# A change to a kernel

A Trainium2 kernel in raw Bass. Each change is traced through the code before it is run; then its result is given, and at the end why.

## The inputs

From the reference program:

~~~python
D_MODEL = 1024
BATCH = 1
SEQ = 1024
DEPTH = 2
DEC_BATCH = 8
DEC_SEQ = 8
PAST_LEN = 1024
PAGE_SIZE = 128
N_SB_LAYERS = (DEPTH + 1) // 2
N_RET_LAYERS = DEPTH // 2
H_A = 8
HD_A = 64
W_A = H_A * HD_A
SB_BIAS_INIT = -6.0
H_B = 4
DK_B = 128
DV_B = 128
F_B = H_B * DK_B
W_B = H_B * DV_B
H_C = 4
DK_C = 256
DV_C = 512
QK_C = H_C * DK_C
W_C = H_C * DV_C
W_EVEN_IN = 4 * W_A + 2 * F_B + 2 * W_B
W_EVEN_MIX = W_A + W_B
W_ODD_IN = 2 * QK_C + 2 * W_C
SPLITS_EVEN = (W_A, 2 * W_A, 3 * W_A, 4 * W_A, 4 * W_A + F_B, 4 * W_A + 2 * F_B, 4 * W_A + 2 * F_B + W_B)
SPLITS_ODD = (QK_C, 2 * QK_C, 2 * QK_C + W_C)
Q_BLOCK = 128
HGRN_CHUNK = 64
RET_CHUNK = 128
ROPE_BASE = 10000.0
NORM_EPS = 1e-6
kernel_name = 'stickbreak_hgrn2_retention_decoder_step'
_drawn_inputs = setup_inputs
def setup_inputs(seed: int = 0) -> dict:
    key = jax.random.key(seed)
    ks = jax.random.split(key, 17)
    f32 = jnp.float32
    n_pages = PAST_LEN // PAGE_SIZE
    n_used = DEC_BATCH * n_pages
    n_pool = (5 * n_used + 3) // 4
    nrm = jax.random.normal
    x_prompt = nrm(ks[0], (BATCH, SEQ, D_MODEL), f32)
    x_sample = nrm(ks[1], (DEC_BATCH, DEC_SEQ, D_MODEL), f32)
    cache_k = nrm(ks[2], (N_SB_LAYERS, n_pool, PAGE_SIZE, H_A, HD_A), f32)
    cache_v = nrm(ks[3], (N_SB_LAYERS, n_pool, PAGE_SIZE, H_A, HD_A), f32)
    page_table = jax.random.permutation(ks[4], n_pool)[:n_used].reshape(DEC_BATCH, n_pages).astype(jnp.int32)
    state_hgrn = 0.5 * nrm(ks[5], (N_SB_LAYERS, DEC_BATCH, H_B, DK_B, DV_B), f32)
    state_ret = 0.5 * nrm(ks[6], (N_RET_LAYERS, DEC_BATCH, H_C, DK_C, DV_C), f32)
    norm_g = 1.0 + 0.1 * nrm(ks[7], (DEPTH, D_MODEL), f32)
    w_in_even = nrm(ks[8], (N_SB_LAYERS, D_MODEL, W_EVEN_IN), f32) * D_MODEL ** -0.5
    w_out_even = nrm(ks[9], (N_SB_LAYERS, W_EVEN_MIX, D_MODEL), f32) * W_EVEN_MIX ** -0.5
    q_norm_g = 1.0 + 0.1 * nrm(ks[10], (N_SB_LAYERS, HD_A), f32)
    k_norm_g = 1.0 + 0.1 * nrm(ks[11], (N_SB_LAYERS, HD_A), f32)
    sb_logit_bias = SB_BIAS_INIT + 0.1 * nrm(ks[16], (N_SB_LAYERS, H_A), f32)
    hgrn_lower_bounds = 0.5 * nrm(ks[12], (N_SB_LAYERS + 1, F_B), f32)
    hgrn_out_norm_g = 1.0 + 0.1 * nrm(ks[13], (N_SB_LAYERS, DV_B), f32)
    w_in_odd = nrm(ks[14], (N_RET_LAYERS, D_MODEL, W_ODD_IN), f32) * D_MODEL ** -0.5
    w_out_odd = nrm(ks[15], (N_RET_LAYERS, W_C, D_MODEL), f32) * W_C ** -0.5
    return {'x_prompt': x_prompt, 'x_sample': x_sample, 'cache_k': cache_k, 'cache_v': cache_v,
            'page_table': page_table, 'state_hgrn': state_hgrn, 'state_ret': state_ret,
            'norm_g': norm_g, 'w_in_even': w_in_even, 'w_out_even': w_out_even,
            'q_norm_g': q_norm_g, 'k_norm_g': k_norm_g, 'sb_logit_bias': sb_logit_bias,
            'hgrn_lower_bounds': hgrn_lower_bounds,
            'hgrn_out_norm_g': hgrn_out_norm_g, 'w_in_odd': w_in_odd, 'w_out_odd': w_out_odd}
def setup_inputs(seed=0):
    import zlib
    import numpy as np
    out = dict(_drawn_inputs(seed))
    spreads = {}
    factors = {'q_norm_g': 64.0, 'sb_logit_bias': 64.0, 'cache_k': 8.0, 'cache_v': 8.0}
    for name, (base, spread) in spreads.items():
        noise = np.random.default_rng([zlib.crc32(name.encode()), seed]).standard_normal(out[name].shape)
        drawn = base * np.exp(spread * noise) if base else spread * noise
        out[name] = __import__('jax').numpy.asarray(drawn.astype(out[name].dtype))
    for name, factor in factors.items():
        out[name] = (out[name] * factor).astype(out[name].dtype)
    return out
~~~

## The kernel

This version passes the check below. Parts that the changes do not touch are left out, as marked.

~~~python
from contextlib import ExitStack, contextmanager
import numpy as np
import concourse.bass as bass
from concourse import mybir
F32 = mybir.dt.float32
F32R = mybir.dt.float32r
I32 = mybir.dt.int32
ACT = mybir.ActivationFunctionType
ALU = mybir.AluOpType
AX_X = mybir.AxisListType.X
P = 128
D = 1024
KD = D // P
TP = 1024
NS, LS = 8, 8
TS = NS * LS
T = TP + TS
NT = TP // P + 1
HA, DA = 8, 64
# ... lines 20 to 22 left out
HC, DK, DV = 4, 256, 512
WC = HC * DV
PAGE = 128
NPAGE = 8
# ... lines 27 to 31 left out
WBLK = 256
# ... lines 33 to 43 left out
def by_head(x):
    full = x.rearrange("f t -> (f t)")
    nr = x.shape[0] // (HC * P)
    prompt = full[0:x.shape[0] * TP].rearrange("(h p c r t) -> h p c r t", p=P, h=HC, r=nr, t=P)
    sample = full[x.shape[0] * TP:].rearrange("(p h r t) -> h p r t", p=P, h=HC, r=nr)
    return prompt, sample
def rows_of(t):
    return P if t < NT - 1 else TS
UNITS = {"norm": NT, "copy": NT, "silu_tm": NT, "silu": 12, "plain": 12, "rotary": 12}
BY_VECTOR = ("norm", "copy", "rotary")
BY_TOKEN = ("norm", "copy", "silu_tm")
NSLOT = 4
NBANK = 6
NSTAGE = 3
def project_in(nc, tag, x_of, gain_dram, weight, segments, consts, qk_gain_dram=None):
    with nc.cleanup_on_exit(), ExitStack() as ctx:
        sb = lambda n, s, d=F32: ctx.enter_context(nc.sbuf_tensor(f"{tag}_{n}", s, d))
        sem = lambda n: nc.alloc_semaphore(f"{tag}_{n}")
# ... lines 62 to 68 stand in the diff
        square = sb("square", [P, D])
        ssum = sb("ssum", [P, NT])
        std = sb("std", [P, NT])
        rstd = sb("rstd", [P, NT])
        gain = sb("gain", [P, KD])
        h_f = sb("h_f", [P, 2, 4, P])
        ident = sb("ident", [P, P])
        eps = sb("eps", [P, 1])
        raw = sb("raw", [P, 2, KD // 2, WBLK])
        w_hi = sb("w_hi", [P, NSLOT, KD, WBLK], F32R)
        w_lo = sb("w_lo", [P, NSLOT, KD, WBLK], F32R)
        stage_tm = sb("stage_tm", [P, NSTAGE, 2 * WBLK])
        if even:
            stage_fm = sb("stage_fm", [P, 2, T])
            qk_gain = sb("qk_gain", [P, 2, DA])
            head_sq = sb("head_sq", [P, 2, 2 * WBLK])
# ... lines 85 to 87 left out
            head_n = sb("head_n", [P, 2, 2 * WBLK])
        else:
            stage_rot = sb("stage_rot", [P, 2, 2, T])
            cos = sb("cos", [P, T])
            sin = sb("sin", [P, T])
# ... lines 93 to 95 left out
        sumsq_done, std_done, rstd_done, xn_done = sem("sumsq"), sem("std"), sem("rstd"), sem("xn")
        turned, gained, hi_done, lo_done = sem("turned"), sem("gained"), sem("hi"), sem("lo")
# ... lines 98 to 104 stand in the diff
        left_fm = [sem("left_fm0"), sem("left_fm1")]
        eps_set = sem("eps_set")
# ... lines 107 to 112 left out
        def starts():
            at = dict(pair=0, unit=0, tm=0, fm=0, norm=0, staged=0)
            for kind, n, place in segments:
# ... lines 116 to 118 left out
                at["tm"] += n * UNITS[kind] * (kind in BY_TOKEN)
# ... lines 120 to 155 left out
        def _(pool):
            pool.sem_inc(w_used, 2)
            with pool.Fori(0, NBLK // NSLOT) as turn_of_slots:
                for slot in range(NSLOT):
                    if slot % 2 == 0:
                        pool.wait_ge(w_used, 2 * turn_of_slots + slot // 2 + 2)
                    for half in range(2):
                        r = raw[:, half, :, :]
                        hi = w_hi[:, slot, half * 4:half * 4 + 4, :]
                        lo = w_lo[:, slot, half * 4:half * 4 + 4, :]
                        pool.wait_ge(raw_in[half], 16 * NSLOT * turn_of_slots + 16 * slot + 16)
                        pool.sem_inc(w_at_hand, 1)
                        nc.gpsimd.tensor_copy(hi, r).then_inc(w_hi_done, 1)
                        pool.wait_ge(w_hi_done, 2 * NSLOT * turn_of_slots + 2 * slot + half + 1)
                        nc.gpsimd.tensor_tensor(lo, r, hi.bitcast(F32), ALU.subtract).then_inc(w_split, 1)
        @block.tensor
        def _(pe):
# ... lines 173 to 182 left out
            def product(out, pairs, opens_pair):
                for j, (stationary, moving) in enumerate(pairs):
# ... lines 185 to 187 left out
                return mm.then_inc(full, 1)
            def parts(h, w):
                return ((h[0], w[0]), (h[0], w[1]), (h[1], w[0]))
            def tiles_of(kind, j):
                if kind in BY_TOKEN:
# ... lines 193 to 195 left out
            def unit(kind, at, it, sub, u):
                pe.wait_ge(free, it * UNITS[kind] + (at["unit"] + u + 1))
# ... lines 198 to 208 stand in the diff
                    g0, gn = GROUPS[g]
                    out = of[:, 0:gn]
                    cols = slice(f * P, f * P + P)
                    ops = [(w, h) for c in range(KD)
                           for h, w in parts((h_hi[:, c, g0:g0 + gn], h_lo[:, c, g0:g0 + gn]),
                                             (w_hi[:, 2 * pair + s, c, cols], w_lo[:, 2 * pair + s, c, cols]))]
                product(out, ops, u == 0)
            pe.sem_inc(free, NBANK)
# ... lines 217 to 220 left out
            early_units = UNITS[first] if first in BY_TOKEN else UNITS[first] // 2
            for t in range(NT):
                transpose_tile(t)
                while early < min(NBANK, early_units) and tiles_of(first, early) <= t - 1:
                    if early == 0:
                        pe.wait_ge(w_split, 4 if first in BY_TOKEN else 2)
# ... lines 227 to 233 stand in the diff
                    pe.wait_ge(free, at["unit"] + NBANK)
                was_by_vector = kind in BY_VECTOR
                with two_by_two(pe, n) as pairs:
                    for it, sub in pairs:
                        for u in range(UNITS[kind]):
                            if kind in BY_TOKEN:
# ... lines 240 to 243 left out
                            if at["pair"] or sub or u >= early:
                                unit(kind, at, it, sub, u)
        @block.scalar
        def _(act):
            for i in range(NSTAGE):
                act.sem_inc(left_tm[i], 16)
            for i in range(2):
                act.sem_inc(left_fm[i], 16)
            def cast_hi(t, k):
                r = rows_of(t)
                act.wait_ge(gained, 2 * t + k + 1)
                nc.scalar.copy(h_hi[:, 4 * k:4 * k + 4, t * P:t * P + r], h_f[:, k, :, 0:r]).then_inc(hi_done, 1)
            def act_unit(kind, place, at, it, sub, u):
                j = u % 6
                r = rows_of(u) if kind in BY_TOKEN else P
                src = bank[(at["unit"] + sub * UNITS[kind] + u) % NBANK]
# ... lines 260 to 269 stand in the diff
                    nc.scalar.activation(head_std[0:r, two, :], head_ss[0:r, two, :], ACT.Sqrt,
                                         bias=eps[0:r, :], scale=1.0 / DA).then_inc(head_std_done, 1)
                    act.wait_ge(staged, it * UNITS[kind] + (at["staged"] + u + 1) + 1)
# ... lines 273 to 279 stand in the diff
                if kind in BY_TOKEN:
                    for s in range(2):
                        act.dma_start(place(u, it * 2 * WBLK + s * WBLK),
                                      stage_tm[0:r, slot, s * WBLK:(s + 1) * WBLK]).then_inc(left_tm[slot], 16)
                s = u // 6
                if kind in ("silu", "plain"):
# ... lines 286 to 289 left out
                    act.wait_ge(full, this)
                    if g == 0:
                        act.wait_ge(left_fm[slot], it * 32 + 16 * ((at["fm"] + row) // 2) + 16)
                    nc.scalar.activation(stage_fm[:, slot, g0:g0 + gn], src[:, 0:gn],
                                         ACT.Silu if kind == "silu" else ACT.Copy).then_inc(free, 1)
                    if g == 2:
                        act.wait_ge(free, this + NBANK)
                        act.dma_start(place(it * 4 + row), stage_fm[:, slot, :]).then_inc(left_fm[slot], 16)
                if kind == "rotary" and j == 5:
# ... lines 299 to 305 left out
                    act.dma_start(sample[head], stage_rot[:, s, :, TP:T]).then_inc(left_fm[s], 16)
# ... lines 307 to 320 left out
            for kind, n, place, at in starts():
                with two_by_two(act, n) as pairs:
                    for it, sub in pairs:
                        for u in range(UNITS[kind]):
                            act_unit(kind, place, at, it, sub, u)
            tm = sum(n * UNITS[k] for k, n, _ in segments if k in BY_TOKEN)
            fm = sum(n * {"silu": 4, "plain": 4, "rotary": 2}.get(k, 0) for k, n, _ in segments)
            for i in range(NSTAGE):
                act.wait_ge(left_tm[i], 32 * (tm // NSTAGE) + 16)
            for i in range(2):
                act.wait_ge(left_fm[i], (16 if even else 48) * (fm // 2) + 16)
        @block.vector
        def _(dve):
            nc.vector.memset(eps[:], EPS).then_inc(eps_set, 1)
            dve.sem_inc(head_ss_done, 2)
            dve.sem_inc(staged, 1)
            def gain_and_split(t):
                r = rows_of(t)
                for k in range(2):
                    dve.wait_ge(turned, 2 * t + k + 1)
                    if t >= 1:
                        dve.wait_ge(lo_done, 2 * t + k - 1)
                        dve.wait_ge(hi_done, 2 * t + k - 1)
                    dve.tensor_tensor(h_f[:, k, :, 0:r], turn[k][:, :, 0:r],
                                      gain[:, 4 * k:4 * k + 4].unsqueeze(2).to_broadcast([P, 4, r]), ALU.mult).then_inc(gained, 1)
                for k in range(2):
                    hi = h_hi[:, 4 * k:4 * k + 4, t * P:t * P + r]
# ... lines 348 to 353 stand in the diff
                r = rows_of(u) if kind in BY_TOKEN else P
                src = bank[(at["unit"] + sub * UNITS[kind] + u) % NBANK]
# ... lines 356 to 361 stand in the diff
                    dve.wait_ge(head_sq_done, nth)
                    dve.tensor_reduce(head_ss[0:r, two, :], heads(head_sq[0:r, two, :]), AX_X, ALU.add).then_inc(head_ss_done, 1)
# ... lines 364 to 366 left out
                    dve.tensor_tensor(heads(head_n[0:r, two, :]), heads(src[0:r, :]),
                                      head_rstd[0:r, two, :].unsqueeze(2).to_broadcast([r, HA, DA]), ALU.mult).then_inc(free, 1)
                    dve.wait_ge(free, this + NBANK)
# ... lines 370 to 372 left out
                elif kind == "copy":
                    dve.wait_ge(full, this)
                    dve.wait_ge(left_tm[slot], slot_left)
                    dve.tensor_copy(stage_tm[0:r, slot, :], src[0:r, :]).then_inc(free, 1)
                elif j % 2 == 1:
# ... lines 378 to 382 left out
                    dve.wait_ge(full, this)
# ... lines 384 to 388 left out
                    dve.wait_ge(free, this + NBANK)
                    if j == 1:
                        dve.wait_ge(left_fm[s], it * 48 + 48 * (at["fm"] // 2) + 16)
                    dve.tensor_tensor(stage_rot[:, s, 0, g0:g0 + gn], rot[:, 0, 0:gn], rot[:, 2, 0:gn], ALU.subtract).then_inc(staged, 1)
                    dve.tensor_tensor(stage_rot[:, s, 1, g0:g0 + gn], rot[:, 3, 0:gn], rot[:, 1, 0:gn], ALU.add).then_inc(staged, 1)
            dve.wait_ge(const_in, NCONST)
            for t in range(NT):
                r = rows_of(t)
# ... lines 397 to 403 left out
                if t >= 1:
                    gain_and_split(t - 1)
# ... lines 406 to 412 stand in the diff
                                dve_unit(kind, at, it, sub, u, norm_segments)
                norm_segments += kind == "norm"
class Pages:
    def __init__(self, nc, ctx, cache_k, cache_v, page_table):
        sb = lambda n, s, d=F32: ctx.enter_context(nc.sbuf_tensor(n, s, d))
# ... lines 418 to 442 left out
def attend_prompt(nc, q_tm, k_tm, v_tm, gate_fm, bias_dram, mix_fm, consts, pages):
    with nc.cleanup_on_exit(), ExitStack() as ctx:
        sb = lambda n, s, d=F32: ctx.enter_context(nc.sbuf_tensor(f"ap_{n}", s, d))
        sem = lambda n: nc.alloc_semaphore(f"ap_{n}")
        NQ = 512
        NZ, NX, ND, NW = 6, 6, 5, 3
# ... lines 449 to 479 left out
        summed, w_done, pv_done = sem("summed"), sem("w"), sem("pv")
# ... lines 481 to 489 left out
        def _(sp):
# ... lines 491 to 493 left out
            for p in range(NPAIR):
                cols = slice(p * P, p * P + P)
# ... lines 496 to 508 left out
        def _(pool):
            with pool.Fori(0, NPAIR) as p:
                for i in range(NSTEP):
                    lo, m = steps[i][3], i % ND
# ... lines 513 to 520 left out
        def _(pe):
# ... lines 522 to 526 left out
            with pe.Fori(0, NPAIR) as p:
# ... lines 528 to 535 left out
                for k in range(-1, NS2 + 2):
                    i = 2 * (k + 1)
                    if i < NSTEP:
                        _, half, kb, lo = steps[i]
                        pe.wait_ge(w_done, NSTEP * p + i + 2)
                        keys, queries = slice(kb * P, kb * P + P), slice(half * NQ + lo, (half + 1) * NQ)
                        for j, (kk, qq) in enumerate(((qk_hi, qk_hi), (qk_hi, qk_lo), (qk_lo, qk_hi))):
                            for e in range(2):
                                rows = slice(DA * e, DA * e + DA)
# ... lines 545 to 552 left out
                    for j in (2 * k - 4, 2 * k - 3):
                        if not 0 <= j < NSTEP:
                            continue
                        e, half, kb, lo = steps[j]
                        rows = slice(DA * e, DA * e + DA)
# ... lines 558 to 562 left out
                    for j in (2 * k - 2, 2 * k - 1):
                        if not 0 <= j < NSTEP:
                            continue
                        lo = steps[j][3]
# ... lines 567 to 578 left out
        def _(act):
# ... lines 580 to 585 left out
            with act.Fori(0, NPAIR) as p:
# ... lines 587 to 592 left out
                def weigh(j):
                    e, _, _, lo = steps[j]
# ... lines 595 to 614 left out
        def _(dve):
# ... lines 616 to 621 left out
            with dve.Fori(0, NPAIR) as p:
# ... lines 623 to 627 left out
                for i in range(4):
                    hi = turned_to(qk_hi, i).bitcast(F32)
# ... lines 630 to 633 left out
                def cap(i):
                    e, _, _, lo = steps[i]
# ... lines 636 to 640 left out
                def drop(j):
                    e, _, _, lo = steps[j]
# ... lines 643 to 654 left out
                def finish(j):
                    e, half, _, _ = steps[j]
                    rows = slice(DA * e, DA * e + DA)
                    cols = slice(half * NQ, half * NQ + NQ)
# ... lines 659 to 672 left out
def attend_samples(nc, q_tm, k_tm, v_tm, gate_fm, bias_dram, mix_fm, consts, pages):
    with nc.cleanup_on_exit(), ExitStack() as ctx:
        sb = lambda n, s, d=F32: ctx.enter_context(nc.sbuf_tensor(f"as_{n}", s, d))
        sem = lambda n: nc.alloc_semaphore(f"as_{n}")
        ps = lambda n, s: ctx.enter_context(nc.psum_tensor(f"as_{n}", s, F32))
        HP = HA // 2
        ROWS, NU = HA * LS, 2 * NPAGE
# ... lines 680 to 691 left out
        gate, mix = sb("gate", [P, HP, TS]), sb("mix", [P, HP, TS])
# ... lines 693 to 739 left out
        def _(pool):
# ... lines 741 to 744 left out
            with pool.Fori(0, NTURN) as it:
                for i in range(2):
                    pool.wait_ge(new_logits, 2 * it + 1)
                    for s in range(2):
                        for e in range(2):
                            rows = slice(DA * e, DA * e + DA)
# ... lines 751 to 955 left out
def hgrn(nc, q_fm, f_fm, v_tm, gate_fm, bounds, out_gain, state_in, state_prompt, state_samples, mix_fm, consts):
    with nc.cleanup_on_exit(), ExitStack() as ctx:
        sb = lambda n, s, d=F32: ctx.enter_context(nc.sbuf_tensor(f"hg_{n}", s, d))
        two = lambda n, s: [sb(f"{n}{i}", s) for i in range(2)]
        sem = lambda n: nc.alloc_semaphore(f"hg_{n}")
        ps = lambda n, s: ctx.enter_context(nc.psum_tensor(f"hg_{n}", s, F32))
        NL, NCH, NG = 7, TP // P, 2
        NSLOT = NL + 2
# ... lines 964 to 988 left out
        on, mix = sb("on", [P, 4 * P]), sb("mix", [P, T])
# ... lines 990 to 1098 left out
        def _(act):
# ... lines 1100 to 1130 left out
            def squares(h, g):
                src, _, tok = outputs_of(g)
# ... lines 1133 to 1136 left out
            def scales(h, g):
                _, ss, tok = outputs_of(g)
# ... lines 1139 to 1173 left out
        def _(dve):
# ... lines 1175 to 1188 left out
            def pick(h, l):
# ... lines 1190 to 1194 left out
                for g in range(NG):
                    ins = dve.copy_predicated(scores[h % 2][:, 4 * g:4 * g + 4, :], mask, sc[2 * (l % 2) + g][:])
# ... lines 1197 to 1209 left out
            def scores_slot(h, l):
# ... lines 1211 to 1216 left out
                if l == 1:
# ... lines 1218 to 1220 left out
                    for bb, tt, n in zip(chunks(b[h]), chunks(tail), (P, LS)):
                        ins = dve.tensor_tensor(tt, bb[:, :, n - 1:].to_broadcast([P, bb.shape[1], n]), bb, ALU.subtract)
# ... lines 1223 to 1230 left out
            def finish(h, g):
                src, _, tok = outputs_of(g)
# ... lines 1233 to 1283 left out
        def _(pe):
            pe.wait_ge(const_in, NCONST)
            def scores_slot(h, l):
# ... lines 1287 to 1295 left out
                for c in range(NCH):
                    tok = slice(c * P, c * P + P)
# ... lines 1298 to 1306 left out
            def rest(h):
# ... lines 1308 to 1344 left out
                for c in range(NCH):
                    tok = slice(c * P, c * P + P)
# ... lines 1347 to 1352 left out
                def sums(g):
                    _, ss, tok = outputs_of(g)
                    pe.wait_ge(sq_done, 3 * h + g + 1)
                    pe.matmul(ss, ones[:], sq[g % 2][:, 0:tok.stop - tok.start], start=True, stop=True).then_inc(sum_done, 1)
# ... lines 1357 to 1379 left out
def project_out_alone(nc, tag, mix_fm, weight, x_of, y_of):
    with nc.cleanup_on_exit(), ExitStack() as ctx:
        sb = lambda n, s, d=F32: ctx.enter_context(nc.sbuf_tensor(f"{tag}_{n}", s, d))
        sem = lambda n: nc.alloc_semaphore(f"{tag}_{n}")
        K, NH = weight.shape[0] // P, D // 512
        NRAW = 4
        bank = [[ctx.enter_context(nc.psum_tensor(f"{tag}_bank{s}{n}", [P, 512], F32)) for n in range(NH)] for s in range(2)]
        raw = sb("raw", [P, NRAW, D])
        w_hi, w_lo = sb("w_hi", [P, K, D], F32R), sb("w_lo", [P, K, D], F32R)
        mix = sb("mix", [P, 2, K, P])
        m_hi, m_lo = sb("m_hi", [P, 2, K, P], F32R), sb("m_lo", [P, 2, K, P], F32R)
        xy = sb("xy", [P, 2, D])
        raw_in = [sem(f"raw{i}") for i in range(NRAW)]
# ... lines 1393 to 1399 stand in the diff
        NTURN = (NT - 1) // 2
        def later(turn):
# ... lines 1402 to 1405 left out
        def _(sp):
            def load(t, slot, r, turn):
                if later(turn):
                    sp.wait_ge(m_split, t - 1)
                sp.dma_start(mix[:, slot, :, 0:r], mix_cols[:, :, bass.ds(t * P, r)]).then_inc(mix_in[slot], 16)
            for c in range(K):
# ... lines 1412 to 1416 left out
                if c >= K - 2:
# ... lines 1418 to 1423 left out
        def _(pool):
            def load(t, slot, r, turn):
                if later(turn):
                    pool.wait_ge(y_left[slot], 16 * turn)
                pool.dma_start(xy[0:r, slot, :], x_of(t)).then_inc(x_in[slot], 16)
            for c in range(1, K, 2):
                if c < 4:
                    load(c // 2, c // 2, P, 0)
                r, hi = raw[:, c % NRAW, :], w_hi[:, c, :]
                pool.wait_ge(raw_in[c % NRAW], 16 * (c // NRAW) + 16)
                nc.gpsimd.tensor_copy(hi, r).then_inc(odd_hi, 1)
                pool.wait_ge(odd_hi, c // 2 + 1)
                nc.gpsimd.tensor_tensor(w_lo[:, c, :], r, hi.bitcast(F32), ALU.subtract).then_inc(odd_split, 1)
            with pool.Fori(1, NTURN) as it:
                for slot in range(2):
                    load(2 * it + slot, slot, P, it)
            load(NT - 1, 0, TS, NTURN)
# ... lines 1441 to 1451 stand in the diff
                pe.wait_ge(added, t - 1)
                for c in range(K):
                    mm = chunk(slot, c, r)
                mm.then_inc(full, 1)
            pe.wait_ge(m_split, 2)
            for c in range(K):
                pe.wait_ge(*split_by(c))
                for slot in range(2):
                    mm = chunk(slot, c, P)
                    if c == K - 1:
                        mm.then_inc(full, 1)
# ... lines 1463 to 1467 left out
        def _(act):
            def split_hi(t, slot, r, turn):
                act.wait_ge(mix_in[slot], 16 * turn + 16)
                if later(turn):
                    act.wait_ge(full, t - 1)
                nc.scalar.copy(m_hi[:, slot, :, 0:r], mix[:, slot, :, 0:r]).then_inc(m_hi_done, 1)
            def store(t, slot, r):
                act.wait_ge(added, t + 1)
                act.dma_start(y_of(t), xy[0:r, slot, :]).then_inc(y_left[slot], 16)
            split_hi(0, 0, P, 0)
            split_hi(1, 1, P, 0)
            for c in range(0, K, 2):
                act.wait_ge(raw_in[c % NRAW], 16 * (c // NRAW) + 16)
                nc.scalar.copy(w_hi[:, c, :], raw[:, c % NRAW, :]).then_inc(even_hi, 1)
# ... lines 1482 to 1490 left out
            act.wait_ge(y_left[1], 16 * NTURN)
        @block.vector
# ... lines 1493 to 1506 stand in the diff
            for c in range(0, K, 2):
                dve.wait_ge(even_hi, c // 2 + 1)
                dve.tensor_tensor(w_lo[:, c, :], raw[:, c % NRAW, :], w_hi[:, c, :].bitcast(F32), ALU.subtract).then_inc(even_split, 1)
            with dve.Fori(1, NTURN) as it:
                for slot in range(2):
                    split_lo(2 * it + slot, slot, P)
                    add(2 * it + slot - 2, slot, P, it - 1)
            split_lo(NT - 1, 0, TS)
            add(NT - 3, 0, P, NTURN - 1)
            add(NT - 2, 1, P, NTURN - 1)
            add(NT - 1, 0, TS, NTURN)
# ... lines 1518 to 1520 left out
def retention_out(nc, q_fm, k_fm, v_tm, g_tm, state_in, state_prompt, state_samples, mix_fm, consts, weight, x_of, y_of):
    with nc.cleanup_on_exit(), ExitStack() as ctx:
        sb = lambda n, s, d=F32: ctx.enter_context(nc.sbuf_tensor(f"rt_{n}", s, d))
        sem = lambda n: nc.alloc_semaphore(f"rt_{n}")
        ps = lambda n, s: ctx.enter_context(nc.psum_tensor(f"rt_{n}", s, F32))
        NCH, J, R = TP // P, DK // P, DV // P
        NGRP, SEQS = 2, NS // 2
        ROWS = SEQS * LS
        NSTEP = HC * NCH
        NQ, NV = 3, 3
# ... lines 1531 to 1535 left out
        tr = ps("tr", [P, R, P])
        yp = [ps("y0", [P, 512]), ps("y1", [P, 512])]
# ... lines 1538 to 1542 left out
        eps, pick = sb("eps", [P, 1]), sb("pick", [P, ROWS])
# ... lines 1544 to 1552 left out
        state = sb("state", [P, J, DV])
        s0 = [sb(f"s0{i}", [P, J, DV]) for i in range(SEQS)]
        s1 = [sb(f"s1{i}", [P, J, DV]) for i in range(2)]
# ... lines 1556 to 1562 stand in the diff
        y_r, raw_r = y[:].bitcast(F32R), raw[:].bitcast(F32R)
        vs_hi, vs_lo = (raw_r[0:TS, r:r + 2, :].rearrange("t a n -> t (a n)").rearrange("t (h n) -> t h n", h=HC) for r in (0, 2))
        raw_of = lambda h: raw if h else y[:, 3:3 + R, :]
# ... lines 1566 to 1571 left out
        raw_in, y_in = [sem(f"raw_in{i}") for i in range(R)], [sem(f"y_in{t}") for t in range(NT)]
# ... lines 1573 to 1577 left out
        kt_done, kd_rounded, kd_split = sem("kt"), sem("kd_rounded"), sem("kd_split")
        v_rounded, v_split, qd_done = sem("v_rounded"), sem("v_split"), sem("qd")
        o_done, u_done, us_done = sem("o"), sem("u"), sem("us")
# ... lines 1581 to 1587 stand in the diff
        (q_cols, q_cols_s), (k_cols, k_cols_s) = by_head(q_fm), by_head(k_fm)
        v_rows, g_rows = (t.rearrange("t (h n) -> t h n", n=DV) for t in (v_tm, g_tm))
        w_rows = weight.rearrange("(c p) n -> p c n", p=P)
# ... lines 1591 to 1596 left out
        unit_of = {x: m for m, x in enumerate(units)}
        outs = [(n // NCH, t) for n in range(NSTEP) for t in ((6, NT - 1) if n % NCH == 6 else (n % NCH,))]
        out_of = {x: i for i, x in enumerate(outs)}
# ... lines 1600 to 1609 left out
        def stack_rows(seq, part):
            at = seq % SEQS * ROWS + part * LS
            return slice(at, at + LS)
        def parts_of(m):
            kind, n = units[m]
# ... lines 1615 to 1621 stand in the diff
                h, c = divmod(n, NCH)
                for dst, src in ((q, q_cols), (k, k_cols)):
                    sp.dma_start(dst[:, n % NQ], src[h, :, c]).then_inc(qk_in[n % NQ], 16)
# ... lines 1625 to 1633 left out
            def load_gs(h, grp):
                at = TP + grp * ROWS
                for s in range(SEQS):
                    sp.dma_start(g_s[s * ROWS:(s + 1) * ROWS, grp, :], g_rows[at:at + ROWS, h]).then_inc(gs_in[grp], 16)
            def load_raw(h):
                for r in range(R):
                    sp.dma_start(raw_of(h)[:, r, :], w_rows[:, h * R + r, :]).then_inc(raw_in[r], 16)
            def load_y(t):
                sp.dma_start(y[0:rows_of(t), t, :], x_of(t)).then_inc(y_in[t], 16)
            load_qk(0)
            load_v(0)
            for dst, src in ((q_s, q_cols_s), (k_s, k_cols_s)):
                sp.dma_start(dst, src.rearrange("h p j t -> p h j t")).then_inc(smp_qk, 16)
            sp.dma_start(v_s[:], v_rows[TP:T]).then_inc(smp_v, 16)
# ... lines 1648 to 1709 left out
        def _(pool):
# ... lines 1711 to 1714 left out
            def stack_keys(seq):
                rows, grp = slice(seq * LS, seq * LS + LS), seq // SEQS
# ... lines 1717 to 1746 left out
        def _(pe):
# ... lines 1748 to 1761 left out
            def turn_out(m):
                pe.wait_ge(gated, m + 1)
                if m:
                    pe.wait_ge(m_split, m)
                for r in range(R):
                    part = og[:, m % 2, r * P:r * P + P]
                    if units[m][0] == "step":
                        mm = pe.transpose(tr[:, r, :], part, ident[:])
                    else:
                        mm = pe.matmul(tr[:, r, 0:ROWS], part, pick[:], start=(r == 0), stop=True, skip_group_check=True)
                mm.then_inc(tr_done, 1)
            def sample_outputs(h, grp):
# ... lines 1774 to 1777 left out
                rows, out = slice(grp * ROWS, (grp + 1) * ROWS), o[m % 2]
                for s in range(SEQS):
                    pe.matmul(out[s * ROWS:(s + 1) * ROWS, :], scm_s[rows, h, rows], v_s[rows, h], start=True, stop=False,
                              skip_group_check=True, tile_position=(grp * ROWS, s * ROWS))
                for j in range(J):
                    for s in range(SEQS):
                        mm = pe.matmul(out[s * ROWS:(s + 1) * ROWS, :], qd_s[:, h, j, rows], s0[s][:, j], start=False,
# ... lines 1785 to 1794 stand in the diff
                        pe.wait_ge(added, 2 * (n_out - 1) + half + 1)
                    else:
                        pe.wait_ge(first_ks, HC)
# ... lines 1798 to 1806 stand in the diff
            pe.wait_ge(table_in, NTABLE)
            scores(0)
# ... lines 1809 to 1819 left out
            for n in range(NSTEP):
# ... lines 1821 to 1854 left out
                grp, rows = c // SEQS, slice(c % SEQS * ROWS, c % SEQS * ROWS + 3 * LS)
# ... lines 1856 to 1870 left out
        def _(act):
# ... lines 1872 to 1900 left out
            def round_mix(m):
# ... lines 1902 to 1906 left out
                hi, _, src = parts_of(m)
# ... lines 1908 to 1917 left out
            def stack(seq):
                rows, grp = slice(seq * LS, seq * LS + LS), seq // SEQS
# ... lines 1920 to 1925 left out
            for h in range(HC):
                act.wait_ge(first_kt, HC)
                src = yp[h // 2][0:TS, h % 2 * DK:(h % 2 + 1) * DK].rearrange("t (j n) -> t j n", j=J)
# ... lines 1929 to 1952 left out
        def _(dve):
            nc.vector.memset(eps[:], EPS).then_inc(eps_set, 1)
            def prepare(n):
# ... lines 1956 to 1961 left out
                dve.scalar_tensor_tensor(kd_lo[:, n % 2], kt, k_dec[:, h:h + 1], kd_hi[:, n % 2].bitcast(F32),
                                         ALU.mult, ALU.subtract).then_inc(kd_split, 1)
                dve.wait_ge(scm_rounded, n + 1)
                dve.tensor_tensor(scm_lo[:, n % 2], scm[:, n % 2], scm_hi[:, n % 2].bitcast(F32), ALU.subtract).then_inc(scm_split, 1)
# ... lines 1966 to 1975 left out
            def split_mix(m):
                hi, lo, src = parts_of(m)
                dve.wait_ge(m_rounded, m + 1)
                dve.tensor_tensor(lo, src, hi.bitcast(F32), ALU.subtract).then_inc(m_split, 1)
            def split_weights(h):
                for r in range(0, R, 2):
                    dve.wait_ge(w_rounded, R * h + r + 1)
                    dve.tensor_tensor(w_lo[:, r, :], raw_of(h)[:, r, :], w_hi[:, r, :].bitcast(F32), ALU.subtract).then_inc(w_split_d, 1)
            def add(h, t):
                rows = rows_of(t)
                if h == 0:
                    dve.wait_ge(y_in[t], 16)
                for half in range(2):
                    cols = slice(half * 512, half * 512 + 512)
# ... lines 1990 to 1995 stand in the diff
            dve.wait_ge(table_s_in, 16)
            dve.wait_ge(first_sc, 1)
            dve.tensor_tensor(scm_s[:], u[0][0:TS, 0:HC * TS].rearrange("t (h s) -> t h s", h=HC), decay_s, ALU.mult).then_inc(first_scm, 1)
            for h in range(HC):
                src = yp[h // 2][0:TS, h % 2 * DK:(h % 2 + 1) * DK].rearrange("t (j n) -> t j n", j=J)
                dve.wait_ge(first_ks_hi, HC)
                dve.scalar_tensor_tensor(ks_lo[:, h], src, k_dec_s[:, h:h + 1], ks_hi[:, h].bitcast(F32),
                                         ALU.mult, ALU.subtract).then_inc(first_ks, 1)
            dve.wait_ge(first_vs_hi, 1)
            dve.tensor_tensor(vs_lo, v_s[:], vs_hi.bitcast(F32), ALU.subtract).then_inc(first_vs, 1)
            prepare(1)
            for n in range(NSTEP):
# ... lines 2008 to 2010 left out
                for j in range(J):
# ... lines 2012 to 2014 left out
                    else:
                        dve.wait_ge(state_done, J * (n - 1) + j + 1)
                        dve.scalar_tensor_tensor(state[:, j], state[:, j], gamma[h] ** P, u[j][:], ALU.mult, ALU.add).then_inc(state_done, 1)
# ... lines 2018 to 2056 left out
def shape_tables():
# ... lines 2058 to 2087 left out
    rows = lambda x, n=P: np.broadcast_to(x, (n, *x.shape)).reshape(n, -1)
# ... lines 2089 to 2125 left out
    def head_fm(x, first=0):
# ... lines 2127 to 2154 left out
~~~

## The check

Each version is built for the chip and then run in the instruction-level simulator with its race detector on. The run must end, and the outputs must be finite and agree with the reference within bounds. A version can fail by a data race, a semaphore race, a deadlock, NaN or inf, wrong values, a read of memory that it has not written, or a refusal by the build. The simulator fills memory that was never written with NaN and refuses most reads of bytes that still belong to an earlier tile.

## Change 1, to the kernel above

~~~diff
--- before.py
+++ after.py
@@ -62,7 +62,7 @@
         even = tag == "even"
         bank = [ctx.enter_context(nc.psum_tensor(f"{tag}_bank{i}", [P, 512], F32)) for i in range(NBANK)]
         turn = [ctx.enter_context(nc.psum_tensor(f"{tag}_turn{i}", [P, 4, P], F32)) for i in range(2)]
-        h_hi = sb("h_hi", [P, KD, T], F32R)
+        h_hi = sb("h_hi", [P, KD, T + TS], F32R)
         h_lo = sb("h_lo", [P, KD, T], F32R)
         x_in = sb("x_in", [P, 2, D])
         x_n = sb("x_n", [P, 2, D])
@@ -98,7 +98,7 @@
         raw_in = [sem("raw0"), sem("raw1")]
         w_hi_done, w_split, w_used = sem("w_hi"), sem("w_split"), sem("w_used")
         w_at_hand = sem("w_at_hand")
-        full = sem("full")
+        full, folded = sem("full"), sem("folded")
         free = sem("free")
         staged = sem("staged")
         left_tm = [sem(f"left_tm{i}") for i in range(NSTAGE)]
@@ -198,11 +198,14 @@
                 of = bank[(at["unit"] + sub * UNITS[kind] + u) % NBANK]
                 pair = (at["pair"] + sub) % 2
                 if kind in BY_TOKEN:
-                    tok = slice(u * P, u * P + rows_of(u))
-                    out = of[0:rows_of(u), :].rearrange("t (s n) -> t s n", s=2)
+                    tok = slice(u * P, u * P + P)
+                    out = of.rearrange("t (s n) -> t s n", s=2)
                     ws = slice(2 * pair, 2 * pair + 2)
-                    ops = [(h, w) for c in range(KD)
-                           for h, w in parts((h_hi[:, c, tok], h_lo[:, c, tok]), (w_hi[:, ws, c, :], w_lo[:, ws, c, :]))]
+                    if u < NT - 1:
+                        ops = [(h, w) for c in range(KD)
+                               for h, w in parts((h_hi[:, c, tok], h_lo[:, c, tok]), (w_hi[:, ws, c, :], w_lo[:, ws, c, :]))]
+                    else:
+                        ops = [(h_hi[:, c, tok], w[:, ws, c, :]) for c in range(KD) for w in (w_hi, w_lo)]
                 else:
                     s, j = divmod(u, 6)
                     g, f = (j // 2, j % 2) if kind == "rotary" else (j % 3, j // 3)
@@ -227,7 +230,7 @@
                     pe.wait_ge(lo_done, 2 * tiles_of(first, early))
                     unit(first, first_at, 0, 0, early)
                     early += 1
-            pe.wait_ge(lo_done, 2 * NT)
+            pe.wait_ge(lo_done, 2 * NT + 2)
             was_by_vector = True
             for kind, n, _, at in starts():
                 if (kind in BY_VECTOR) != was_by_vector:
@@ -260,10 +263,11 @@
                 this = it * UNITS[kind] + (at["unit"] + u + 1)
                 slot = u % NSTAGE
                 slot_left = it * (32 * UNITS[kind] // NSTAGE) + 32 * ((at["tm"] + u) // NSTAGE) + 16
+                ready = (full, this) if u < NT - 1 or kind not in BY_TOKEN else (folded, it + (at["tm"] // NT + sub + 1))
                 if kind == "norm":
                     nth = it * UNITS[kind] + (at["norm"] + u + 1)
                     two = (at["norm"] + u) % 2
-                    act.wait_ge(full, this)
+                    act.wait_ge(*ready)
                     act.wait_ge(head_ss_done, nth)
                     nc.scalar.activation(head_sq[0:r, two, :], src[0:r, :], ACT.Square).then_inc(head_sq_done, 1)
                     act.wait_ge(head_ss_done, nth + 2)
@@ -273,7 +277,7 @@
                 elif kind == "copy":
                     act.wait_ge(free, this + NBANK)
                 elif kind == "silu_tm":
-                    act.wait_ge(full, this)
+                    act.wait_ge(*ready)
                     act.wait_ge(left_tm[slot], slot_left)
                     nc.scalar.activation(stage_tm[0:r, slot, :], src[0:r, :], ACT.Silu).then_inc(free, 1)
                     act.wait_ge(free, this + NBANK)
@@ -348,6 +352,8 @@
                     dve.wait_ge(hi_done, 2 * t + k + 1)
                     dve.tensor_tensor(h_lo[:, 4 * k:4 * k + 4, t * P:t * P + r], h_f[:, k, :, 0:r],
                                       hi.bitcast(F32), ALU.subtract).then_inc(lo_done, 1)
+                    if t == NT - 1:
+                        dve.tensor_tensor(h_hi[:, 4 * k:4 * k + 4, T:T + TS], h_f[:, k, :, 0:r], hi.bitcast(F32), ALU.subtract).then_inc(lo_done, 1)
             heads = lambda x: x.rearrange("p (h d) -> p h d", d=DA)
             def dve_unit(kind, at, it, sub, u, norm_segments):
                 s, j = divmod(u, 6)
@@ -356,6 +362,13 @@
                 this = it * UNITS[kind] + (at["unit"] + u + 1)
                 slot = u % NSTAGE
                 slot_left = it * (32 * UNITS[kind] // NSTAGE) + 32 * ((at["tm"] + u) // NSTAGE) + 16
+                if kind in BY_TOKEN and u == NT - 1:
+                    dve.wait_ge(full, this)
+                    dve.tensor_tensor(src[0:TS, :], src[0:TS, :], src[TS:P, :], ALU.add).then_inc(folded, 1)
+                    if kind == "copy":
+                        dve.wait_ge(folded, it + (at["tm"] // NT + sub + 1))
+                if kind == "silu_tm":
+                    return
                 if kind == "norm":
                     nth = it * UNITS[kind] + (at["norm"] + u + 1)
                     two = (at["norm"] + u) % 2
@@ -406,7 +419,7 @@
             gain_and_split(NT - 1)
             norm_segments = 0
             for kind, n, _, at in starts():
-                if kind in BY_VECTOR:
+                if kind in BY_VECTOR or kind in BY_TOKEN:
                     with two_by_two(dve, n) as pairs:
                         for it, sub in pairs:
                             for u in range(UNITS[kind]):
@@ -1393,7 +1406,7 @@
         mix_in, x_in, y_left = ([sem(f"{n}{i}") for i in range(2)] for n in ("mix", "x", "left"))
         even_hi, even_split, odd_hi, odd_split = sem("even_hi"), sem("even_split"), sem("odd_hi"), sem("odd_split")
         m_hi_done, m_split = sem("m_hi"), sem("m_split")
-        full, added = sem("full"), sem("added")
+        full, added, summed = sem("full"), sem("added"), sem("summed")
         block = ctx.enter_context(nc.Block())
         w_rows = weight.rearrange("(c p) n -> p c n", p=P)
         mix_cols = mix_fm.rearrange("(c p) t -> p c t", p=P)
@@ -1441,11 +1454,12 @@
         @block.tensor
         def _(pe):
             def chunk(slot, c, r):
-                hi, lo = m_hi[:, slot, c, 0:r], m_lo[:, slot, c, 0:r]
-                for j, (m, w) in enumerate(((hi, w_hi), (hi, w_lo), (lo, w_hi))):
+                hi, lo = m_hi[:, slot, c, :], m_lo[:, slot, c, :]
+                ops = ((hi, w_hi), (hi, w_lo), (lo, w_hi)) if r == P else ((hi, w_hi), (hi, w_lo))
+                for j, (m, w) in enumerate(ops):
                     for n in range(NH):
-                        mm = pe.matmul(bank[slot][n][0:r, :], m, w[:, c, n * 512:n * 512 + 512],
-                                       start=(c == 0 and j == 0), stop=(c == K - 1 and j == 2))
+                        mm = pe.matmul(bank[slot][n][:], m, w[:, c, n * 512:n * 512 + 512],
+                                       start=(c == 0 and j == 0), stop=(c == K - 1 and j == len(ops) - 1))
                 return mm
             def product(t, slot, r):
                 pe.wait_ge(m_split, t + 1)
@@ -1493,14 +1507,19 @@
         def _(dve):
             def split_lo(t, slot, r):
                 hi = m_hi[:, slot, :, 0:r]
+                lo = m_lo[:, slot, :, :] if r == P else m_hi[:, slot, :, r:2 * r]
                 dve.wait_ge(m_hi_done, t + 1)
-                dve.tensor_tensor(m_lo[:, slot, :, 0:r], mix[:, slot, :, 0:r], hi.bitcast(F32), ALU.subtract).then_inc(m_split, 1)
+                dve.tensor_tensor(lo, mix[:, slot, :, 0:r], hi.bitcast(F32), ALU.subtract).then_inc(m_split, 1)
             def add(t, slot, r, turn):
                 dve.wait_ge(full, t + 1)
                 dve.wait_ge(x_in[slot], 16 * turn + 16)
                 for n in range(NH):
                     cols = slice(n * 512, n * 512 + 512)
                     ins = dve.tensor_tensor(xy[0:r, slot, cols], bank[slot][n][0:r, :], xy[0:r, slot, cols], ALU.add)
+                    if r < P:
+                        ins.then_inc(summed, 1)
+                        dve.wait_ge(summed, n + 1)
+                        ins = dve.tensor_tensor(xy[0:r, slot, cols], bank[slot][n][r:2 * r, :], xy[0:r, slot, cols], ALU.add)
                 ins.then_inc(added, 1)
             split_lo(0, 0, P)
             split_lo(1, 1, P)
@@ -1556,7 +1575,7 @@
         ss, rs = sb("ss", [P, 2]), sb("rs", [P, 2])
         og = sb("og", [P, 2, DV])
         m_hi, m_lo = sb("m_hi", [P, 2, R, P], F32R), sb("m_lo", [P, 2, R, P], F32R)
-        ms_hi, ms_lo = sb("ms_hi", [P, R, TS], F32R), sb("ms_lo", [P, R, TS], F32R)
+        ms = sb("ms", [P, R, 2 * TS], F32R)
         raw = sb("raw", [P, R, D])
         w_hi, w_lo = sb("w_hi", [P, R, D], F32R), sb("w_lo", [P, R, D], F32R)
         y = sb("y", [P, NT, D])
@@ -1581,7 +1600,7 @@
         sq_done, ln_done, rs_done, gated, state_done, s1_done = (sem(n) for n in ("sq", "ln", "rs", "gated", "state", "s1"))
         tr_done, m_rounded, m_split = sem("tr"), sem("m_rounded"), sem("m_split")
         w_rounded, w_split_d, w_split_p, w_used = sem("w_rounded"), sem("w_split_d"), sem("w_split_p"), sem("w_used")
-        full, added = sem("full"), sem("added")
+        full, added, summed = sem("full"), sem("added"), sem("summed")
         s1_left = [sem(f"s1_left{i}") for i in range(2)]
         state_left, y_left = sem("state_left"), sem("y_left")
         block = ctx.enter_context(nc.Block())
@@ -1615,7 +1634,8 @@
             if kind == "step":
                 return m_hi[:, n % 2], m_lo[:, n % 2], tr[:]
             cols = slice(n % NGRP * ROWS, (n % NGRP + 1) * ROWS)
-            return ms_hi[:, :, cols], ms_lo[:, :, cols], tr[:, :, 0:ROWS]
+            lo_cols = slice(TS + cols.start, TS + cols.stop)
+            return ms[:, :, cols], ms[:, :, lo_cols], tr[:, :, 0:ROWS]
         @block.sync
         def _(sp):
             def load_qk(n):
@@ -1785,10 +1805,14 @@
                                        stop=(j == J - 1), skip_group_check=True, tile_position=(0, s * ROWS))
                 mm.then_inc(o_done, 1)
             def product_out(h, t):
-                n_out, rows = out_of[h, t], rows_of(t)
+                n_out = out_of[h, t]
                 m = unit_of["step", h * NCH + t] if t < NCH else unit_of["samples", h * NGRP + 1]
                 pe.wait_ge(m_split, m + 1)
-                hi, lo = (m_hi[:, t % 2], m_lo[:, t % 2]) if t < NCH else (ms_hi[:], ms_lo[:])
+                if t < NCH:
+                    hi, lo = m_hi[:, t % 2], m_lo[:, t % 2]
+                    ops = ((hi, w_hi), (hi, w_lo), (lo, w_hi))
+                else:
+                    ops = ((ms, w_hi), (ms, w_lo))
                 for half in range(2):
                     cols = slice(half * 512, half * 512 + 512)
                     if n_out:
@@ -1798,9 +1822,9 @@
                     for r in range(R):
                         if half == 0 and t == 0:
                             pe.wait_ge(w_split_p if r % 2 else w_split_d, R // 2 * h + r // 2 + 1)
-                        for j, (a, b) in enumerate(((hi, w_hi), (hi, w_lo), (lo, w_hi))):
-                            mm = pe.matmul(yp[half][0:rows, :], a[:, r, :], b[:, r, cols], start=(r == 0 and j == 0),
-                                           stop=(r == R - 1 and j == 2))
+                        for j, (a, b) in enumerate(ops):
+                            mm = pe.matmul(yp[half][:], a[:, r, :], b[:, r, cols], start=(r == 0 and j == 0),
+                                           stop=(r == R - 1 and j == len(ops) - 1))
                         if half == 1 and t == NCH - 1 and r < R - 1:
                             mm.then_inc(w_used, 1)
                     mm.then_inc(full, 1)
@@ -1990,6 +2014,9 @@
                     dve.wait_ge(full, 2 * out_of[h, t] + half + 1)
                     if h:
                         dve.wait_ge(added, 2 * out_of[h - 1, t] + half + 1)
+                    if t == NT - 1:
+                        dve.tensor_tensor(y[0:rows, t, cols], yp[half][rows:2 * rows, :], y[0:rows, t, cols], ALU.add).then_inc(summed, 1)
+                        dve.wait_ge(summed, 2 * h + half + 1)
                     dve.tensor_tensor(y[0:rows, t, cols], yp[half][0:rows, :], y[0:rows, t, cols], ALU.add).then_inc(added, 1)
             dve.wait_ge(table_in, NTABLE)
             prepare(0)
~~~

### Trace

1. The hunks, in order.
- `h_hi` grows from T to `T + TS` columns, 1088 to 1152.
- `project_in` gains the semaphore `folded`.
- The token-major PE unit writes all 128 bank rows. For u = 8 it multiplies `h_hi[:, c, 1024:1152]` by `w_hi` and `w_lo`.
- The PE wait on `lo_done` rises to `2 * NT + 2`.
- ACT gets `ready`, on `full` or `folded`, for norm and silu_tm.
- `gain_and_split` writes a second low part into `h_hi[..., T:T + TS]`.
- `dve_unit` folds rows 64:128 into rows 0:64 and increments `folded`. It returns early for silu_tm, and the DVE loop now includes silu_tm.
- `project_out_alone`: new `summed`, full-width stationary operands, low part in `m_hi[..., 64:128]`, two adds for the samples.
- `retention_out`: `ms` [P, R, 128] replaces `ms_hi`/`ms_lo`, new `summed`, two operand pairs for the samples, two adds.

2. Width and writers of `h_hi`. T + TS = 1152, and tok = 1024:1152 ends exactly there. ACT writes 1024:1088 through `cast_hi(8)`. DVE writes 1088:1152 for k = 0 and k = 1, so all eight chunks are covered. Growth is 8 × 64 × 4 = 2048 bytes per partition. The total needs left-out allocations (the rot buffers), so no sum can be formed.

3. Count of `lo_done`. Tiles 0..7 give 16. Tile 8 gives 2 per k, so 4, and the total is 20 = 2 * 9 + 2. The waits inside `gain_and_split` reach at most 2 * 8 + 1 - 1 = 16, all met by tiles 0..7. Early units are at most six and need `tiles_of <= t - 1`, at most 7, so they never touch tile 8. This closes on the new constant 20.

4. Does the stacked product give the right sum? Rows 0:64 hold hi·(w_hi + w_lo), rows 64:128 hold lo·(w_hi + w_lo). Their sum is the former three terms plus lo·w_lo. The arithmetic is sound. The start and stop expressions in `product` are left out.

5. The fold instruction is `dve.tensor_tensor(src[0:TS, :], src[0:TS, :], src[TS:P, :], ALU.add)`. `src` is `bank[...]`, a PSUM tensor, so both inputs lie in PSUM. The Trainium skill's PSUM page states that a VectorE instruction may take at most one tensor input from PSUM, and that with two the second is read as zeros with no error reported. On the chip the lo half would be lost from the sample tokens. Whether the build refuses this, or the simulator models the zeros, does not follow from the code. It is a real fault with an uncertain outcome.

6. What does `it` mean in the wait on `folded`? The body of `two_by_two` is left out, so its meaning comes from its uses. The store goes to `place(u, it * 2 * WBLK + s * WBLK)`, with no `sub`. If `it` were the same for sub 0 and 1, two blocks would be stored on the same columns. Likewise `this = it * UNITS[kind] + (at["unit"] + u + 1)` has no `sub`, yet numbers the fills of `full`, one per unit. The bank index needs a static number, and so uses `sub * UNITS[kind]` in place of `it`. Hence `it` already counts every block, and `sub` is its parity: (0,0), (1,1), (2,0), (3,1).

7. The new target is `it + (at["tm"] // NT + sub + 1)`. One `folded` increment is made per token-major block. `at["tm"] // NT` counts the blocks of earlier token segments. Take a segment starting with B such blocks done:
- it = 0, sub = 0: the fold brings `folded` to B + 1, and the target is B + 1. Met.
- it = 1, sub = 1: the fold brings it to B + 2, but the target is 1 + B + 1 + 1 = B + 3. Not met.
- it = 2, sub = 0: count B + 3, target B + 3. Met, if it were reached.
- it = 3, sub = 1: count B + 4, target B + 5. Not met.
So `sub` is counted twice.

8. Is a token-major block with sub = 1 executed? In the even layer W_A and W_B are 512 = 2 * WBLK, so those segments have one block and sub = 0. In the odd layer W_C = 2048, four blocks of 512 for the values and four for the gate. The segment list itself is left out. Retention reads `v_tm` and `g_tm`, so both are token-major; a wide segment of n = 4 is what `two_by_two` and the `it` terms in `slot_left` serve.

9. Follow the copy kind at it = 1, u = 8. DVE executes `dve.wait_ge(full, this)`, then the fold with `.then_inc(folded, 1)`, then `dve.wait_ge(folded, it + (at["tm"] // NT + sub + 1))`. The count is B + 2 and the wait asks B + 3. Only DVE increments `folded`, and the next increment stands later on the same DVE queue. DVE stops for ever. PE then runs out of free banks and ACT waits for `free`.

10. Follow silu_tm at it = 1, u = 8. ACT waits for B + 3. DVE returns from this unit and goes on to it = 2, u = 8, which is nine units later. PE is allowed `NBANK` = 6 banks and needs ACT's `free` for the blocked unit, so it cannot fill that one. This too is a cycle.

11. `project_out_alone`. For t = 8, slot 0, DVE writes `m_hi[:, 0, :, 64:128]` after `m_hi_done >= 9`. ACT made that increment after `full >= 7`, which means tile 6, the last reader of slot 0, was finished. PE waits `m_split >= 9`. In `add`, each instruction has one PSUM and one SBUF input, and the second add waits `summed >= n + 1`: values 1 and 2. Row 64 is a legal start and `xy` starts at 0; `bank` is in PSUM, so there is one SBUF input only. Closed.

12. `retention_out`. `ms` columns 0:64 are hi and 64:128 lo; group 1 gives 32:64 and 96:128. The four parts fill [P, R, 128] before the product, which waits `m_split` for the group 1 unit. `summed` reaches 2h + half + 1 at each use: 1, 2, then 3, 4, up to 8. The rows 64:128 of `yp` are written by the matmul before they are read. DVE increments `added` only after the second add, so PE cannot refill `yp` early. Closed.

13. Weighing. The double count of `sub` stops DVE on its own semaphore at the second block of the odd layer's token-major copy, on every schedule. The two-PSUM fold is met earlier, in the even layer, but on the chip it reports nothing and would show only in the final comparison, which a hung run does not reach. A refusal by the build for that operand is the main alternative. The forecast is a deadlock on `folded`.

Verdict before the run: it deadlocks (chance of passing: 4 in 100).

### Result

The version was refused by the build.

~~~text
AssertionError: tensor_tensor: in0 and in1 cannot both be in PSUM; an instruction reads at most one non-scalar input from PSUM (copy one to SBUF first)
  line 2139, in build: project_in(nc, "even", x_of, a["norm_g"][0].rearrange("(c p) -> p c", p=P), a["w_in_even"][0], [
  line 336, in project_in: @block.vector
  line 426, in _: dve_unit(kind, at, it, sub, u, norm_segments)
  line 367, in dve_unit: dve.tensor_tensor(src[0:TS, :], src[0:TS, :], src[TS:P, :], ALU.add).then_inc(folded, 1)
~~~

## Trying a fix

Step 5 of the trace found this fault: `in0 and in1 cannot both be in PSUM` is raised by the fold of `src[0:TS, :]` and `src[TS:P, :]`, line 367 in the message, while the even layer is built. Steps 6 to 9 found a second one behind it, the `sub` counted twice; both are mended here.

~~~diff
--- before.py
+++ after.py
@@ -264,5 +264,5 @@
                 slot = u % NSTAGE
                 slot_left = it * (32 * UNITS[kind] // NSTAGE) + 32 * ((at["tm"] + u) // NSTAGE) + 16
-                ready = (full, this) if u < NT - 1 or kind not in BY_TOKEN else (folded, it + (at["tm"] // NT + sub + 1))
+                ready = (full, this) if u < NT - 1 or kind not in BY_TOKEN else (folded, 2 * it + (2 * (at["tm"] // NT) + 3))
                 if kind == "norm":
                     nth = it * UNITS[kind] + (at["norm"] + u + 1)
@@ -339,4 +339,5 @@
             dve.sem_inc(head_ss_done, 2)
             dve.sem_inc(staged, 1)
+            dve.sem_inc(folded, 1)
             def gain_and_split(t):
                 r = rows_of(t)
@@ -365,7 +366,11 @@
                 if kind in BY_TOKEN and u == NT - 1:
                     dve.wait_ge(full, this)
-                    dve.tensor_tensor(src[0:TS, :], src[0:TS, :], src[TS:P, :], ALU.add).then_inc(folded, 1)
+                    low = h_f[0:TS, 0, :, :].rearrange("p a b -> p (a b)")
+                    dve.wait_ge(folded, 2 * it + (2 * (at["tm"] // NT) + 1))
+                    dve.tensor_copy(low, src[TS:P, :]).then_inc(folded, 1)
+                    dve.wait_ge(folded, 2 * it + (2 * (at["tm"] // NT) + 2))
+                    dve.tensor_tensor(src[0:TS, :], src[0:TS, :], low, ALU.add).then_inc(folded, 1)
                     if kind == "copy":
-                        dve.wait_ge(folded, it + (at["tm"] // NT + sub + 1))
+                        dve.wait_ge(folded, 2 * it + (2 * (at["tm"] // NT) + 3))
                 if kind == "silu_tm":
                     return
@@ -418,4 +423,5 @@
                     gain_and_split(t - 1)
             gain_and_split(NT - 1)
+            dve.wait_ge(lo_done, 2 * NT + 2)
             norm_segments = 0
             for kind, n, _, at in starts():
~~~

The low rows now pass through `h_f`, idle once `lo_done` reaches 20, so the add has one PSUM input and needs no new SBUF. With B earlier blocks `folded` goes from 2B + 1 to 2B + 3, and each rewrite of `h_f` waits for the previous add. Remaining risks are the left-out start and stop flags in `product`, the odd layer's SBUF total with the wider `h_hi`, and the left-out waits around `ms`. None is likely to fail. Chance of passing: 77 in 100.

The patched version passed the check.

The pass confirms that the fold through `h_f` is accepted by the build and that the waits on `folded`, at two increments per fold, agree with the fold in every block; the version was not run on a chip. The patch cures the fault and keeps the stacked product. It gives up the single-instruction fold: each fold is now a copy, a wait and an add. No run tested the removal of `sub` alone, so that mend is not proven by itself.

## Why change 1 failed

The Trainium skill's PSUM page lets a VectorE instruction take at most one tensor input from PSUM, and the builder asserts it while the instruction is traced, before any wait is evaluated. Before the change no printed `dve_unit` line paired `src` with another PSUM tensor: the norm multiply takes `head_rstd` and the copy has one input. The adds in `project_out_alone` and `retention_out` pair PSUM with `xy` or `y`.

On a chip. The build refuses this version, so no program exists and nothing reaches a chip.

The trace in hindsight. Step 5 found the exact line and the rule, then left the result open: "Whether the build refuses this, or the simulator models the zeros, does not follow from the code." Step 13 named a refusal by the build as the main alternative, yet put it below the deadlock with no evidence that the builder lets an illegal operand through. The build comes before any semaphore wait, so a refusal decides the result ahead of a deadlock.

The double count of `sub` in steps 6 to 10 is likely a real second fault; no run shows it, since the refusal came first and the patched version no longer has it. The patch's targets count two increments per fold after an initial one, with no term in `sub`, in agreement with step 7, and that version passed. Steps 11 and 12 recount correctly, and the pass agrees with them.

To carry over. When a change adds a VectorE instruction on matmul output, list the memory of each tensor input. Two tensor inputs of a VectorE instruction in PSUM, with pointer scalars and the inputs of the PSUM page's `MATCH_VALUE_LOAD` pairs not counted, are refused by the build, and that ranks before any deadlock found in the same code.
